# A change to a kernel

A Trainium2 kernel in Tile. Each change is traced through the code before it is run; then its result is given, and at the end why.

## The inputs

From the reference program:

~~~python
D_MODEL = 1024
BATCH = 1
SEQ = 256
DEPTH = 2
MEM_LEN = 256
HG_HEADS = 8
HG_KDIM = 128
HG_VDIM = 128
HG_QK_W = HG_HEADS * HG_KDIM
HG_WIDTH = HG_HEADS * HG_VDIM
HG_CHUNK = 64
MLA_HEADS = 8
MLA_NOPE = 64
MLA_ROPE = 32
MLA_VDIM = 64
MLA_WIDTH = MLA_HEADS * MLA_VDIM
MLA_Q_RANK = 256
MLA_KV_RANK = 128
ROPE_THETA = 10000.0
Q_BLOCK = 128
MEM_HEADS = 4
MEM_HDIM = 128
MEM_WIDTH = MEM_HEADS * MEM_HDIM
MIX_WIDTH = HG_WIDTH + MLA_WIDTH + MEM_WIDTH
IN_SIZES = (HG_QK_W, HG_QK_W, HG_WIDTH, HG_WIDTH,
            MLA_Q_RANK, MLA_KV_RANK, MLA_ROPE, MLA_WIDTH,
            MEM_WIDTH, MEM_WIDTH)
IN_WIDTH = sum(IN_SIZES)
IN_OFFSETS = tuple(int(v) for v in np.cumsum(IN_SIZES)[:-1])
DEEPNORM_ALPHA = (2 * DEPTH) ** 0.25
DEEPNORM_BETA = (8 * DEPTH) ** -0.25
RMS_EPS = 1e-6
LN_EPS = 1e-5
NEG_BIG = -1e30
DEPTH_2 = 1
MIX_WIDTH_2 = D_MODEL
ATTN_WIDTH = MIX_WIDTH_2 // 2
POOL_WIDTH = MIX_WIDTH_2 - ATTN_WIDTH
N_HEADS = 8
HEAD_DIM = ATTN_WIDTH // N_HEADS
def setup_inputs(seed=0):
    out = dict(first_inputs(seed))
    for name, value in second_inputs(seed + 1).items():
        if name != "x":
            out[name + "_2"] = value
    return out
def setup_inputs(seed=0):
    import zlib
    import numpy as np
    out = dict(_drawn_inputs(seed))
    spreads = {}
    factors = {'mem': 5.214,
     'hgrn_lb_logits': 3.47,
     'hgrn_out_norm': 7.725,
     'mla_q_norm': 8.0,
     'mla_kv_norm': 8.0,
     'w_mla_uq': 3.646,
     'w_mla_uk': 4.003,
     'w_mla_uv': 2.78,
     'w_mem_k': 5.885,
     'w_mem_v': 5.088,
     'b_ada_2': 4.083,
     'norm1_g_2': 3.833,
     'norm2_g_2': 2.785}
    for name, (base, spread) in spreads.items():
        noise = np.random.default_rng([zlib.crc32(name.encode()), seed]).standard_normal(out[name].shape)
        drawn = base * np.exp(spread * noise) if base else spread * noise
        out[name] = __import__('jax').numpy.asarray(drawn.astype(out[name].dtype))
    for name, factor in factors.items():
        out[name] = (out[name] * factor).astype(out[name].dtype)
    return out
~~~

## The kernel

This version passes the check below. Parts that the changes do not touch are left out, as marked.

~~~python
import math
import numpy as np
import concourse.bass as bass
import concourse.tile as tile
from concourse import mybir
F = mybir.dt.float32
R = mybir.dt.float32r
I32 = mybir.dt.int32
U32 = mybir.dt.uint32
AF = mybir.ActivationFunctionType
OP = mybir.AluOpType
AX = mybir.AxisListType
NOSYNC = mybir.DependencyInfo(mybir.DependencyClass.NoSync, mybir.DependencyReason.DATA)
PSUM = bass.MemoryType.PSUM
S = 256
D = 1024
NL = 2
ALPHA = (2 * NL) ** 0.25
RMS_EPS = 1e-6
LN_EPS = 1e-5
NEG = -1e30
LEVELS = (128, 64, 32, 16, 8, 4, 2, 1)
POOL_W = (2, 4, 8, 16)
KORD = (0, 1, 3, 2)
OQ, OF, OI, OG, OCQ, OMG, OMQ, OMEMG = 0, 1024, 2048, 3072, 4096, 4512, 5024, 5536
# ... lines 26 to 38 left out
        same = (p[:, None] // (2 * h)) == (p[None, :] // (2 * h))
# ... lines 40 to 63 left out
def _fm(w, c0, n):
    k = w.shape[0] // 128
    return [w[:, c:c + 256].reshape(k, 128, 256).transpose(1, 0, 2).reshape(128, -1) for c in range(c0, c0 + n, 256)]
def _tm(w, c0, n):
    k = w.shape[0] // 128
    out = []
    for c in range(c0, c0 + n, 512):
        a = w[:, c:c + 512].reshape(k, 128, 512).transpose(1, 0, 2)
        out += [a[:, j:j + 4].reshape(128, -1) for j in range(0, k, 4)]
    return out
def pack(inp):
# ... lines 75 to 79 left out
    o["pos"] = g["positions"].reshape(1, S)
    wu, wm, ws = [], [], []
    for l in range(NL):
        w = g["w_in"][l]
# ... lines 84 to 95 left out
        uq = np.concatenate([uq[..., :64].reshape(2, 128, 512), uq[..., 64:].reshape(2, 128, 256)], axis=-1)
        ws.append(np.concatenate([uq.transpose(1, 0, 2).reshape(128, 1536), g["w_mla_uk"][l], g["w_mla_uv"][l]], axis=1))
    o["wu"], o["wm"], o["ws"] = np.stack(wu), np.stack(wm), np.stack(ws)
    o["rows1"] = np.concatenate([g["hgrn_out_norm"], g["mla_q_norm"], g["mla_kv_norm"], g["ln_g"], g["ln_b"]], axis=1)
    o["lbl"] = g["hgrn_lb_logits"].reshape(2, 8, 128).transpose(2, 0, 1)
    cols = [g["c_2"].reshape(8, 128).T, g["norm1_g_2"].reshape(8, 128).T, g["norm2_g_2"].reshape(8, 128).T,
# ... lines 102 to 106 left out
    u = _fm(w2, 0, 1024) + _tm(w2, 1024, 1024)
    wo = g["w_out_2"][0].reshape(2, 4, 128, 2, 512)
    for kg in (1, 0):
        for cg in range(2):
            u.append(wo[kg, :, :, cg].transpose(1, 0, 2).reshape(128, 2048))
    u += _fm(g["peer_wq_2"][0], 0, 2048)
    o["wu2"] = np.stack(u)
    o["ws2"] = np.concatenate([g["pool_w_2"][0].transpose(1, 0, 2).reshape(128, 512),
                               g["peer_subkeys_2"][0].transpose(2, 0, 1).reshape(128, 256)], axis=1)
    pu = g["peer_u_2"][0].reshape(128, 64, 2, 8, 128)
    o["pu"] = pu.transpose(1, 4, 2, 3, 0).reshape(64, 128, 2048)
    o["pv"] = g["peer_v_2"][0].reshape(128, 64, 2048)
    return {k: np.ascontiguousarray(v) for k, v in o.items()}
class Prog:
    def __init__(self, tc, I):
        self.tc, self.nc, self.I = tc, tc.nc, I
        self.along, self.mod = [], {}
    def split(self, raw, n):
        nc = self.nc
        wh = self.wp.tile([128, 1024], R, name="wh")
        wl = self.wp.tile([128, 1024], R, name="wl")
        nc.scalar.activation(wh[:, :n], raw[:, :n], AF.Copy)
        nc.vector.tensor_tensor(wl[:, :n], raw[:, :n], wh[:, :n].bitcast(F), op=OP.subtract)
        return wh, wl
    def load(self, src, n):
        raw = self.wp.tile([128, 1024], F, name="raw")
        self.nc.sync.dma_start(raw[:, :n], src)
        return raw
    def unit(self, src, n=1024):
        return self.split(self.load(src, n), n)
    def half_units(self, src):
        for j in range(2):
            yield self.unit(src[:, j * 1024:(j + 1) * 1024])
            self.tick()
    def tick(self):
        while self.along:
            if next(self.along[0], self) is not self:
                return
            self.along.pop(0)
    def mm3(self, ps, a, b, start, stop):
        mm = self.nc.tensor.matmul
        mm(ps, a[0], b[0], start=start, stop=False)
        mm(ps, a[0], b[1], start=False, stop=False)
        return mm(ps, a[1], b[0], start=False, stop=stop)
    def feature(self, src, xt, pool=None):
        ps = self.bank([128, 2, S], pool)
        us = []
        for kg, u in enumerate(self.half_units(src)):
            us.append([t.rearrange("p (k c) -> p k c", k=4) for t in u])
        for m in range(2):
            for kg in range(2):
                for k in range(4):
                    self.mm3(ps[:, m, :], [t[:, k, m * 128:(m + 1) * 128] for t in us[kg]],
                             [t[:, k, :] for t in xt[kg]], kg == 0 and k == 0, kg == 1 and k == 3)
        return ps
    def bank(self, shape, pool=None):
        return (pool or self.pacc).tile(shape, F, name="bank")
    def token(self, srcs, xt, pool=None):
        ps = [self.bank([128, 512], pool) for _ in range(2)]
        n, last = 0, 4 * len(srcs) - 1
        for kg, src in enumerate(srcs):
            for u in self.half_units(src):
                u = [t.rearrange("p (k c) -> p k c", k=2) for t in u]
                for k in range(2):
                    for tt in range(2):
                        self.mm3(ps[tt], [t[:, n % 4, tt * 128:(tt + 1) * 128] for t in xt[kg]],
                                 [t[:, k, :] for t in u], n == 0, n == last)
                    n += 1
        return ps
    def xt_split(self, dst, ps, j):
        nc = self.nc
        nc.scalar.activation(dst[0][:, 2 * j:2 * j + 2, :], ps, AF.Copy)
        nc.vector.tensor_tensor(dst[1][:, 2 * j:2 * j + 2, :], ps, dst[0][:, 2 * j:2 * j + 2, :].bitcast(F), op=OP.subtract)
    def new_xt(self):
        return [self.xtp.tile([128, 4, S], R, name="xh"), self.xtp.tile([128, 4, S], R, name="xl")]
    def transposed(self, src):
        nc = self.nc
        dst = self.new_xt()
        for j in range(2):
            ps = self.pps.tile([128, 2, S], F, name="bank")
            for k in range(2):
                for tt in range(2):
                    nc.tensor.transpose(ps[:, k, tt * 128:(tt + 1) * 128],
                                        src[:, tt, (2 * j + k) * 128:(2 * j + k + 1) * 128], self.ident)
            self.xt_split(dst, ps, j)
        return dst
    def rstd(self, out, ss, scale, eps):
        self.nc.scalar.activation(out, ss, AF.Ln, scale=scale, bias=eps)
        self.nc.scalar.activation(out, out, AF.Exp, scale=-0.5)
    def silu_gate(self, ps, og=None):
        nc = self.nc
        gg = self.h4.tile([128, 2, 512], F, name="gg", bufs=2)
        for tt in range(2):
            g = gg[:, tt, :]
            nc.scalar.activation(g, ps[tt], AF.Exp, scale=-1.0)
            nc.vector.tensor_scalar(g, g, float(2.0 ** 62), None, op0=OP.min)
            nc.scalar.activation(g, g, AF.Ln, bias=1.0)
            nc.scalar.activation(g, g, AF.Exp, scale=-1.0)
            nc.vector.tensor_tensor(g, ps[tt], g, op=OP.mult)
            if og is not None:
                g3 = g.rearrange("p (h d) -> p h d", h=4)
                nc.vector.tensor_tensor(g3, g3, og[:, None, :].to_broadcast([128, 4, 128]), op=OP.mult)
        return gg
    def hgrn_pair(self, l, pair, psf, psq):
        nc = self.nc
        hs = slice(2 * pair, 2 * pair + 2)
        W = 2 * S
        e = self.h2.tile([128, 2, S], F, name="e")
        t2 = self.h2.tile([128, 2, S], F, name="t2")
        t3 = self.h2.tile([128, 2, S], F, name="d")
        q = self.h2.tile([128, 2, S], F, name="q")
        nc.scalar.activation(e, psf, AF.Exp, scale=-1.0)
        nc.vector.tensor_tensor(q, psq, self.oml[:, l, hs][:, :, None].to_broadcast([128, 2, S]), op=OP.mult)
        nc.vector.tensor_scalar(e, e, float(2.0 ** 62), None, op0=OP.min)
        nc.scalar.activation(t2, e, AF.Ln, bias=1.0)
# ... lines 222 to 230 left out
        at = self.h2.tile([128, 2, 3, 128], F, name="at")
        diag = at[:, :, 0:3:2, :]
        for li, half in enumerate(LEVELS + (0,)):
            if half:
                v = lambda t: t.rearrange("p (n w) -> p n w", w=2 * half)
                dt = self.h2.tile([128, W], F, name="d")
                qk = self.h2.tile([128, W], F, name="qk")
                nb = W // (2 * half)
                nc.vector.tensor_tensor(v(dt), v(b), v(b)[:, :, half - 1:half].to_broadcast([128, nb, 2 * half]), op=OP.subtract)
                nc.scalar.activation(v(dt)[:, :, half:], v(dt)[:, :, half:], AF.Exp)
                nc.scalar.activation(v(dt)[:, :, :half], v(dt)[:, :, :half], AF.Exp, scale=-1.0)
                nc.vector.tensor_tensor(v(qk)[:, :, :half], v(dt)[:, :, :half], v(kpf)[:, :, :half], op=OP.mult)
                nc.vector.tensor_tensor(v(qk)[:, :, half:], v(dt)[:, :, half:], v(qf)[:, :, half:], op=OP.mult)
                st, mv = qk, qk
            else:
                st, mv = kpf, qf
            ps = self.pph.tile([128, 2, 2, 128], F, name="bank")
# ... lines 248 to 254 left out
            if half == 128:
                nc.scalar.activation(at[:, :, 1, :], ps[:, :, 0, :], AF.Copy)
                continue
            mk = self.masks[:, li - 1, :][:, None, None, :].to_broadcast([128, 2, 2, 128])
            if half == 64:
                nc.vector.tensor_tensor(diag, ps, mk, op=OP.mult)
            else:
                nc.vector.copy_predicated(diag, mk.bitcast(I32), ps)
        return at
    def hgrn_out(self, ats, v):
        nc = self.nc
        y = self.h4.tile([128, 2, 512], F, name="y")
        for tt in range(2):
            ps = self.pph.tile([128, 4, 128], F, name="bank")
            for h in range(4):
                at = ats[h // 2]
                vs = [v[:, s, h * 128:(h + 1) * 128] for s in range(2)]
                if tt == 0:
                    nc.tensor.matmul(ps[:, h, :], at[:, h % 2, 0, :], vs[0], start=True, stop=True)
                else:
                    nc.tensor.matmul(ps[:, h, :], at[:, h % 2, 1, :], vs[0], start=True, stop=False)
                    nc.tensor.matmul(ps[:, h, :], at[:, h % 2, 2, :], vs[1], start=False, stop=True)
            sq = self.h2.tile([128, 4, 128], F, name="sq", bufs=1)
            ss = self.sm.tile([128, 4], F, name="ss")
# ... lines 279 to 281 left out
            self.rstd(ss, ss, 1.0 / 128, self.eps6)
            nc.vector.tensor_tensor(yt, ps, ss[:, :, None].to_broadcast([128, 4, 128]), op=OP.mult)
        return y
    def softmax(self, s, nh, nk, src):
        nc = self.nc
        mx = self.sm.tile([128, 4], F, name="mx")
        sm = self.sm.tile([128, 4], F, name="smx")
        nc.vector.tensor_reduce(mx[:, :nh], src, axis=AX.X, op=OP.max, negate=True)
        for h in range(nh):
            nc.scalar.activation(s[:, h, :], src[:, h, :], AF.Exp, bias=mx[:, h:h + 1], accum_out=sm[:, h:h + 1])
        nc.vector.reciprocal(sm[:, :nh], sm[:, :nh])
        return sm
    def p_transposed(self, s, nh, nk, pool):
        nc = self.nc
        kb = nk // 128
        pt = self.h2.tile([128, nh * kb, 128], F, name="pt")
        ps = self.bank([128, nh * kb, 128], pool)
        for h in range(nh):
            for k in range(kb):
                nc.tensor.transpose(ps[:, h * kb + k, :], s[:, h, k * 128:(k + 1) * 128], self.ident)
        nc.scalar.activation(pt, ps, AF.Copy)
        return pt
    def attend(self, tt, heads, nk, score, bias, v, dv, y, pools):
# ... lines 305 to 309 left out
        s = self.h2.tile([128, nh, nk], F, name="s")
        if bias is not None:
            bias(s, ps, heads, tt)
            sm = self.softmax(s, nh, nk, s)
        else:
            sm = self.softmax(s, nh, nk, ps)
        pt = self.p_transposed(s, nh, nk, pools[1])
# ... lines 317 to 322 left out
        y3 = y[:, tt, :].rearrange("p (h d) -> p h d", d=dv)[:, hs, :]
        nc.vector.tensor_tensor(y3, po, sm[:, :nh, None].to_broadcast([128, nh, dv]), op=OP.mult)
    def gated(self, y, gg):
        for tt in range(2):
            self.nc.vector.tensor_tensor(y[:, tt, :], y[:, tt, :], gg[:, tt, :], op=OP.mult)
        return self.transposed(y)
    def mla_qkv(self, l, pm, psk, rows, ws):
        nc = self.nc
        cn = self.ml.tile([128, 2, 384], F, name="cn")
        ss = self.sm.tile([128, 4], F, name="ss")
        sq = self.h2.tile([128, 384], F, name="sq", bufs=1)
# ... lines 334 to 341 left out
        cT = self.ml.tile([128, 3, S], F, name="cT")
        for k in range(3):
            ps = self.pps.tile([128, S], F, name="bank")
# ... lines 345 to 348 left out
        qn = self.ml.tile([128, 4, S], F, name="qn")
        qr = self.ml.tile([128, 2, S], F, name="qr")
        kn = self.ml.tile([128, 4, S], F, name="kn")
        v = self.ml.tile([128, 2, 512], F, name="v")
        for j in range(3):
            ps = self.pps.tile([128, 2, S], F, name="bank")
            for m in range(2):
                for k in range(2):
                    c = k * 768 + (2 * j + m) * 128
                    nc.tensor.matmul(ps[:, m, :], ws[:, c:c + 128], cT[:, k, :], start=k == 0, stop=k == 1)
            if j < 2:
                nc.scalar.activation(qn[:, 2 * j:2 * j + 2, :], ps, AF.Copy, scale=sc)
            else:
                nc.scalar.activation(qr, ps, AF.Copy, scale=sc)
        for j in range(2):
            ps = self.pps.tile([128, 2, S], F, name="bank")
            for m in range(2):
                c = 1536 + (2 * j + m) * 128
                nc.tensor.matmul(ps[:, m, :], ws[:, c:c + 128], cT[:, 2, :], start=True, stop=True)
            nc.scalar.activation(kn[:, 2 * j:2 * j + 2, :], ps, AF.Copy)
        for tt in range(2):
            ps = self.pps.tile([128, 512], F, name="bank")
            nc.tensor.matmul(ps, cT[:, 2, tt * 128:(tt + 1) * 128], ws[:, 2048:2560], start=True, stop=True)
            nc.scalar.activation(v[:, tt, :], ps, AF.Copy)
        ps = self.pps.tile([128, 2, S], F, name="bank")
        nc.tensor.matmul(ps, self.perm, qr, start=True, stop=True)
        tmp = self.h2.tile([128, 2, S], F, name="pt")
        sb = self.sin[:, None, :].to_broadcast([128, 2, S])
        cb = self.cos[:, None, :].to_broadcast([128, 2, S])
        nc.vector.tensor_tensor(tmp, ps, sb, op=OP.mult)
        nc.vector.tensor_tensor(qr, qr, cb, op=OP.mult)
        nc.vector.tensor_tensor(qr, qr, tmp, op=OP.add)
        kr0 = self.h2.tile([32, S], F, name="pt")
        nc.scalar.activation(kr0, psk, AF.Copy)
        ps = self.pps.tile([128, 2, S], F, name="bank")
        nc.tensor.matmul(ps[:, 0, :], self.rep[:32, :], kr0, start=True, stop=True)
        nc.tensor.matmul(ps[:, 1, :], self.reps[:32, :], kr0, start=True, stop=True)
        kr = self.ml.tile([128, S], F, name="kr")
        tk = self.h2.tile([128, S], F, name="pt")
# ... lines 388 to 391 left out
    def mla_attend(self, qkv):
        nc = self.nc
        qn, qr, kn, kr, v = qkv
        y = self.h4.tile([128, 2, 512], F, name="y")
        def score(ps, h, tt, nk):
            a, c = h // 2, (h % 2) * 64
            nc.tensor.matmul(ps, qn[c:c + 64, a, tt * 128:(tt + 1) * 128], kn[c:c + 64, a, :nk], start=True, stop=False)
            a, c = h // 4, (h % 4) * 32
            nc.tensor.matmul(ps, qr[c:c + 32, a, tt * 128:(tt + 1) * 128], kr[c:c + 32, :nk], start=False, stop=True)
        def bias(s, ps, heads, tt):
            n = len(heads)
            d = slice(tt * 128, (tt + 1) * 128)
            nc.vector.tensor_tensor(s[:, :, d], ps[:, :, d], self.causal[:, None, :].to_broadcast([128, n, 128]), op=OP.add)
            if tt:
                nc.vector.tensor_copy(s[:, :, :128], ps[:, :, :128])
# ... lines 407 to 410 left out
    def mem_attend(self, mq, mk, mv):
        nc = self.nc
        y = self.h4.tile([128, 2, 512], F, name="y")
        def score(ps, h, tt, nk):
            nc.tensor.matmul(ps, mq[:, h, tt * 128:(tt + 1) * 128], mk[:, h, :], start=True, stop=True)
        for tt in range(2):
            for h0 in (0, 2):
                self.attend(tt, [h0, h0 + 1], 256, score, None, mv, 128, y, [self.pps] * 3)
        return y
    def mem_kv(self, l):
        nc, I = self.nc, self.I
        mt = []
        for kg in range(2):
            t = self.new_xt()
            raw = self.load(I["memT"][:, 4 * kg:4 * kg + 4, :].rearrange("p k t -> p (k t)"), 1024)
            f = [a.rearrange("p k t -> p (k t)") for a in t]
            nc.scalar.activation(f[0], raw, AF.Copy)
            nc.vector.tensor_tensor(f[1], raw, f[0].bitcast(F), op=OP.subtract)
            mt.append(t)
        mk = self.ml.tile([128, 4, S], F, name="mk")
        mv = self.ml.tile([128, 2, 512], F, name="mv")
        for j in range(2):
            ps = self.feature(I["wu"][l, j], mt, self.pps)
            nc.scalar.activation(mk[:, 2 * j:2 * j + 2, :], ps, AF.Copy)
        ps = self.token([I["wu"][l, 2], I["wu"][l, 3]], mt, self.pps)
        for tt in range(2):
            nc.scalar.activation(mv[:, tt, :], ps[tt], AF.Copy)
        return mk, mv
    def misc(self, l, xt):
        ps = [self.pacc.tile([128, 512], F, name="bank") for _ in range(2)]
        pk = self.pacc.tile([32, S], F, name="bank")
        us = []
        for kg in range(2):
            for j in range(2):
                u = self.unit(self.I["wm"][l, kg][:, j * 832:(j + 1) * 832], 832)
                u = [t[:, :832].rearrange("p (k c) -> p k c", k=2) for t in u]
                for k in range(2):
                    n = 4 * kg + 2 * j + k
                    for tt in range(2):
                        self.mm3(ps[tt][:, :384], [t[:, n % 4, tt * 128:(tt + 1) * 128] for t in xt[kg]],
                                 [t[:, k, :384] for t in u], n == 0, n == 7)
                    self.mm3(pk, [t[:, k, 384:416] for t in u], [t[:, n % 4, :] for t in xt[kg]], n == 0, n == 7)
        return ps, pk
    def layer(self, l, x, xt, mem):
        nc, I = self.nc, self.I
        W = I["wu"][l]
        rows = self.h4.tile([128, 512], F, name="rowsa", bufs=1)
        nc.sync.dma_start(rows, I["rows1"][l:l + 1, 0:512].to_broadcast([128, 512]))
        ws = self.ml.tile([128, 2560], F, name="ws")
        nc.sync.dma_start(ws, I["ws"][l])
        lnr = self.ml.tile([128, 2, 1024], F, name="lnr")
        nc.sync.dma_start(lnr.rearrange("p a b -> p (a b)"), I["rows1"][l:l + 1, 512:2560].to_broadcast([128, 2048]))
        pm, pk = self.misc(l, xt)
        qkv = self.mla_qkv(l, pm, pk, rows, ws)
        n = 4
        ats, vs, gs, ys = [], [], [], {}
        def pair(j):
            nonlocal n
            pf = self.feature(W[n], xt)
            pq = self.feature(W[n + 1], xt)
            n += 2
            ats.append(self.hgrn_pair(l, j, pf, pq))
        def tok():
            nonlocal n
            n += 2
            return self.token([W[n - 2], W[n - 1]], xt)
        def values():
            pi = tok()
            v = self.h4.tile([128, 2, 512], F, name="hv", bufs=1)
            for tt in range(2):
                nc.scalar.activation(v[:, tt, :], pi[tt], AF.Copy)
            vs.append(v)
# ... lines 483 to 488 left out
        pair(2)
        ys[0] = self.gated(y0, gs[0])
        values()
        pair(3)
        y1 = self.hgrn_out(ats[2:], vs[1])
        mq = self.ml.tile([128, 4, S], F, name="mq")
        for j in range(2):
            ps = self.feature(W[n], xt)
            n += 1
            nc.scalar.activation(mq[:, 2 * j:2 * j + 2, :], ps, AF.Copy, scale=1.0 / math.sqrt(128))
        y3 = self.mem_attend(mq, mem[0], mem[1])
        gs.append(self.silu_gate(tok(), rows[:, 0:128]))
        ys[1] = self.gated(y1, gs[1])
        ys[3] = self.gated(y3, self.silu_gate(tok()))
        ys[2] = self.gated(y2, self.silu_gate(tok()))
        nxt = None
        self.along += [self.ada(p, self.h4, "y") for p in ((0, 4) if l == 0 else (1, 2))]
        po = [[self.pacc.tile([128, 512], F, name="bank") for _ in range(2)] for _ in range(2)]
        for i, kg in enumerate(KORD):
            if i == 2 and l + 1 < NL:
                nxt = self.mem_kv(l + 1)
            for cg in range(2):
                for j, u in enumerate(self.half_units(W[n])):
                    u = [t.rearrange("p (k c) -> p k c", k=2) for t in u]
                    for k in range(2):
                        for tt in range(2):
                            self.mm3(po[tt][cg], [t[:, 2 * j + k, tt * 128:(tt + 1) * 128] for t in ys[kg]],
                                     [t[:, k, :] for t in u], i == 0 and j == 0 and k == 0, i == 3 and j == 1 and k == 1)
                n += 1
        for tt in range(2):
            xs = x[:, tt, :]
            st = self.sm.tile([128, 2, 6], F, name="bst")
            ag = self.sm.tile([128, 2], F, name="bag")
            for cg in range(2):
                c = slice(cg * 512, (cg + 1) * 512)
                nc.vector.scalar_tensor_tensor(xs[:, c], xs[:, c], float(ALPHA), po[tt][cg], op0=OP.mult, op1=OP.add)
                nc.vector.bn_stats(st[:, cg, :], xs[:, c])
            nc.vector.bn_aggr(ag, st.rearrange("p a b -> p (a b)"))
            self.rstd(ag[:, 1:2], ag[:, 1:2], 1.0, self.eps5)
            nc.vector.scalar_tensor_tensor(xs, xs, ag[:, 0:1], lnr[:, 0, :], op0=OP.subtract, op1=OP.mult)
            nc.vector.scalar_tensor_tensor(xs, xs, ag[:, 1:2], lnr[:, 1, :], op0=OP.mult, op1=OP.add)
        return nxt
    def x_transposed(self, x):
        return [self.transposed(x[:, :, kg * 512:(kg + 1) * 512]) for kg in range(2)]
    def setup(self, cp, c0):
        nc, I = self.nc, self.I
        ca = cp.tile([128, 1540], F, name="ca")
        nc.sync.dma_start(ca, I["ca"][:, 128:1668])
        self.ident = c0.tile([128, 128], F, name="ident")
        nc.sync.dma_start(self.ident, I["ca"][:, 0:128])
        self.rep, self.reps = ca[:, 0:128], ca[:, 128:256]
        self.perm, self.causal = ca[:, 256:384], ca[:, 384:512]
        self.masks = ca[:, 512:1536].rearrange("p (m t) -> p m t", m=8)
        cols = ca[:, 1536:1540]
        eps = c0.tile([128, 2], F, name="eps")
# ... lines 544 to 546 left out
        self.smask = cp.tile([128, 2 * S], F, name="smask")
        nc.vector.memset(self.smask, 1.0)
        nc.vector.memset(self.smask[:, 0:2 * S:S], 0.0)
        pi_ = self.h2.tile([128, S], I32, name="pi_", tag="e")
        nc.sync.dma_start(pi_, I["pos"].to_broadcast([128, S]))
        ang = self.h2.tile([128, S], F, name="ang", tag="q")
        nc.vector.tensor_copy(ang, pi_)
        nc.vector.tensor_scalar(ang, ang, cols[:, 0:1], None, op0=OP.mult)
        self.cos = cp.tile([128, S], F, name="cos")
        self.sin = cp.tile([128, S], F, name="sin")
        tmp = self.h2.tile([128, S], F, name="tmpr", tag="t2")
# ... lines 558 to 576 left out
        self.tc.add_manual_dep(self.pin.ins, last.ins.name, NOSYNC, reason="the set is loaded behind the sines")
        nc.vector.tensor_scalar(self.sin, self.sin, cols[:, 1:2], None, op0=OP.mult)
        lg = cp.tile([128, 2, 8], F, name="lg")
        nc.sync.dma_start(lg, I["lbl"])
        mx = cp.tile([128, 8], F, name="lgm")
        nc.vector.tensor_tensor(mx, lg[:, 0, :], lg[:, 1, :], op=OP.max)
        nc.vector.tensor_tensor(lg, lg, mx[:, None, :].to_broadcast([128, 2, 8]), op=OP.subtract)
        ex = nc.scalar.activation(lg, lg, AF.Exp)
        self.tc.add_manual_dep(ex.ins, self.pin.ins.name, NOSYNC, reason="the set holds both functions")
        nc.vector.tensor_tensor(mx, lg[:, 0, :], lg[:, 1, :], op=OP.add)
        nc.vector.reciprocal(mx, mx)
        nc.vector.tensor_tensor(lg, lg, mx[:, None, :].to_broadcast([128, 2, 8]), op=OP.mult)
        self.lb = cp.tile([128, 2, 8], F, name="lb")
        self.oml = cp.tile([128, 2, 8], F, name="oml")
# ... lines 591 to 593 left out
        nc.vector.tensor_scalar(self.oml, self.lb, -1.0, 1.0, op0=OP.mult, op1=OP.add)
    def ada_setup(self, mo):
        nc, I = self.nc, self.I
        self.c2 = mo.tile([128, 76], F, name="c2")
        nc.sync.dma_start(self.c2, I["cols2"])
        sc = mo.tile([128, 8], F, name="sc")
        c = self.c2[:, 0:8]
        nc.scalar.activation(sc, c, AF.Exp, scale=-1.0)
        nc.vector.tensor_scalar(sc, sc, float(2.0 ** 62), None, op0=OP.min)
        nc.scalar.activation(sc, sc, AF.Ln, bias=1.0)
        nc.scalar.activation(sc, sc, AF.Exp, scale=-1.0)
        nc.vector.tensor_tensor(sc, sc, c, op=OP.mult)
        self.sc = sc
        self.mcol = mo.tile([128, 48], F, name="mcol")
        self.ones = mo.tile([128, 1], F, name="ones")
        nc.vector.memset(self.ones, 1.0)
    def ada(self, part, pool, tag):
        nc, I = self.nc, self.I
        acc = pool.tile([128, 1024], F, name="macc", tag=tag)
        for k in range(8):
            raw = self.load(I["wada"][part, k], 1024)
            if k == 0:
                nc.vector.tensor_scalar(acc, raw, self.sc[:, 0:1], None, op0=OP.mult)
            else:
                nc.vector.scalar_tensor_tensor(acc, raw, self.sc[:, k:k + 1], acc, op0=OP.mult, op1=OP.add)
            if k < 7:
                yield
        ps = self.pps.tile([128, 8], F, name="bank")
        for n in range(8):
            nc.tensor.matmul(ps[:, n:n + 1], acc[:, n * 128:(n + 1) * 128], self.ones, start=True, stop=True)
        c = slice(8 * part, 8 * part + 8)
        nc.vector.tensor_tensor(self.mcol[:, c], ps, self.c2[:, 28 + 8 * part:36 + 8 * part], op=OP.add)
        if part in (1, 4):
            g = self.c2[:, 8:16] if part == 1 else self.c2[:, 16:24]
            nc.vector.tensor_scalar(self.mcol[:, c], self.mcol[:, c], 1.0, None, op0=OP.add)
            nc.vector.tensor_tensor(self.mcol[:, c], self.mcol[:, c], g, op=OP.mult)
        self.mod[part] = self.mcol[:, c]
        yield
    def rows_of(self, col, pool, name):
        nc = self.nc
        row = pool.tile([128, 1024], F, name=name, bufs=1)
        for h in range(2):
            ps = self.pps.tile([128, 4, 128], F, name="bank")
            for n in range(4):
                nc.tensor.matmul(ps[:, n, :], col[:, 4 * h + n:4 * h + n + 1].to_broadcast([128, 128]), self.ident, start=True, stop=True)
            nc.scalar.activation(row[:, h * 512:(h + 1) * 512], ps.rearrange("p a b -> p (a b)"), AF.Copy)
        return row
    def norm_transposed(self, x, scale, shift, pool, tmp):
        nc = self.nc
        ss = self.sm.tile([128, 2], F, name="nss")
        xn = tmp.tile([128, 2, D], F, name="xn")
        for tt in range(2):
            nc.scalar.activation(xn[:, tt, :], x[:, tt, :], AF.Square, accum_out=ss[:, tt:tt + 1])
            self.rstd(ss[:, tt:tt + 1], ss[:, tt:tt + 1], 1.0 / D, self.eps6)
            nc.vector.tensor_scalar(xn[:, tt, :], x[:, tt, :], ss[:, tt:tt + 1], None, op0=OP.mult)
        out = []
        for kg in range(2):
            dst = [pool.tile([128, 4, S], R, name=f"{n}{kg}") for n in ("nh", "nl")]
            for j in range(2):
                ps = self.pps.tile([128, 2, S], F, name="bank")
                for k in range(2):
                    f = 4 * kg + 2 * j + k
                    for tt in range(2):
                        nc.tensor.transpose(ps[:, k, tt * 128:(tt + 1) * 128], xn[:, tt, f * 128:(f + 1) * 128], self.ident)
                t = tmp.tile([128, 2, S], F, name="nt", bufs=2)
                for k in range(2):
                    f = 4 * kg + 2 * j + k
                    nc.scalar.activation(t[:, k, :], ps[:, k, :], AF.Identity, scale=scale[:, f:f + 1], bias=shift[:, f:f + 1])
                self.xt_split(dst, t, j)
            out.append(dst)
        return out
    def dilated(self, hp, qT, kT, v):
        nc = self.nc
        y = hp.tile([128, 2, 512], F, name="y2")
        def score(ps, h, tt, nk):
            a, c = h // 2, (h % 2) * 64
            nc.tensor.matmul(ps, qT[c:c + 64, a, tt * 128:(tt + 1) * 128], kT[c:c + 64, a, :nk], start=True, stop=True)
        def bias(s, ps, heads, tt):
            c = slice(128, 384) if tt else slice(0, 128)
            nc.vector.tensor_tensor(s, ps, self.alibi[:, heads[0]:heads[1] + 1:2, c], op=OP.add)
        for tt in range(2):
            for h in (0, 1, 4, 5):
                self.attend(tt, [h, h + 2], (tt + 1) * 128, score, bias, v, 64, y, [self.pacc, self.pph, self.pps])
        return y
    def block2(self, x):
        nc, I, tc = self.nc, self.I, self.tc
        W = I["wu2"]
        with tc.tile_pool(name="b2", bufs=1) as bp:
            self.h2 = bp
            cb = bp.tile([128, 2816], F, name="cb")
            nc.sync.dma_start(cb, I["cb"][:, 0:2816])
            band = cb[:, 0:2048].rearrange("p (g s t) -> p g s t", g=4, s=2)
            dist, lcnt = cb[:, 2048:2432], cb[:, 2432:2816]
            self.alibi = bp.tile([128, 8, 384], F, name="alibi")
            for h in range(8):
                nc.vector.scalar_tensor_tensor(self.alibi[:, h, :], dist, -float(2.0 ** -(h + 1)), lcnt, op0=OP.mult, op1=OP.add)
            wp = bp.tile([128, 512], F, name="wpool")
            nc.sync.dma_start(wp, I["ws2"][:, 0:512])
            ht = self.norm_transposed(x, self.mod[1], self.mod[0], bp, bp)
            qT = bp.tile([128, 4, S], F, name="q2")
            kT = bp.tile([128, 4, S], F, name="k2")
            for j in range(4):
                ps = self.feature(W[j], ht)
                nc.scalar.activation((qT, kT)[j // 2][:, 2 * (j % 2):2 * (j % 2) + 2, :], ps, AF.Copy, scale=0.125 if j < 2 else 1.0)
            v = bp.tile([128, 2, 512], F, name="v2")
            u = bp.tile([128, 2, 512], F, name="u2")
            for dst, j in ((v, 4), (u, 6)):
                ps = self.token([W[j], W[j + 1]], ht)
                for tt in range(2):
                    nc.scalar.activation(dst[:, tt, :], ps[tt], AF.Copy)
            ya = self.dilated(bp, qT, kT, v)
            yp = [bp.tile([128, 4, S], R, name=n) for n in ("yph", "ypl")]
            for j in range(2):
                ps = self.pps.tile([128, 2, S], F, name="bank")
                for g in range(2):
                    for s in range(2):
                        nc.tensor.matmul(ps[:, g, :], u[:, s, (2 * j + g) * 128:(2 * j + g + 1) * 128], band[:, 2 * j + g, s, :],
                                         start=s == 0, stop=s == 1)
                mx = bp.tile([128, 2, S], F, name="mixed", bufs=2)
                nc.scalar.activation(mx, ps, AF.Copy)
                ps = self.pps.tile([128, 2, S], F, name="bank")
                for g in range(2):
                    nc.tensor.matmul(ps[:, g, :], wp[:, (2 * j + g) * 128:(2 * j + g + 1) * 128], mx[:, g, :], start=True, stop=True)
                mx = bp.tile([128, 2, S], F, name="mixed", bufs=2)
                nc.vector.tensor_tensor(mx, ps, self.c2[:, 24 + 2 * j:26 + 2 * j][:, :, None].to_broadcast([128, 2, S]), op=OP.mult)
                self.xt_split(yp, mx, j)
            self.xtp = bp
            yt = {0: self.transposed(ya), 1: yp}
            g1 = self.rows_of(self.mod[2], bp, "g1")
            po = [[self.pacc.tile([128, 512], F, name="bank") for _ in range(2)] for _ in range(2)]
            n = 8
            for i, kg in enumerate((1, 0)):
                for cg in range(2):
                    for j, w in enumerate(self.half_units(W[n])):
                        w = [t.rearrange("p (k c) -> p k c", k=2) for t in w]
                        for k in range(2):
                            for tt in range(2):
                                self.mm3(po[tt][cg], [t[:, 2 * j + k, tt * 128:(tt + 1) * 128] for t in yt[kg]],
                                         [t[:, k, :] for t in w], i == 0 and j == 0 and k == 0, i == 1 and j == 1 and k == 1)
                    n += 1
            for tt in range(2):
                for cg in range(2):
                    c = slice(cg * 512, (cg + 1) * 512)
                    t = bp.tile([128, 512], F, name="res", bufs=2)
                    nc.vector.tensor_tensor(t, po[tt][cg], g1[:, c], op=OP.mult)
                    nc.vector.tensor_tensor(x[:, tt, c], x[:, tt, c], t, op=OP.add)
    def topk(self, vals, idx, src, nseg):
        v = self.nc.vector
        for g in range(nseg):
            for r in range(2):
                c = slice(8 * r, 8 * r + 8)
                v.max(out=vals[:, g, c], in_=src[:, g, :])
                v.max_index(out=idx[:, g, c], in_max=vals[:, g, c], in_values=src[:, g, :])
                if r == 0:
                    v.match_replace(out=src[:, g, :], in_to_replace=vals[:, g, c], in_values=src[:, g, :], imm_value=-3.0e38)
    def route(self, tp, s, tt, iota, sel):
        nc = self.nc
        sv = tp.tile([128, 16, 16], F, name="sv")
        si = tp.tile([128, 16, 16], U32, name="si")
        self.topk(sv, si, s, 16)
        sif = tp.tile([128, 16, 16], F, name="sif")
        nc.vector.tensor_copy(sif, si)
        cand = tp.tile([128, 8, 16, 16], F, name="cand")
        nc.vector.tensor_tensor(cand, sv[:, 0:16:2, :, None].to_broadcast([128, 8, 16, 16]),
                                sv[:, 1:16:2, None, :].to_broadcast([128, 8, 16, 16]), op=OP.add)
        tv = tp.tile([128, 8, 16], F, name="tv")
        tpos = tp.tile([128, 8, 16], U32, name="tpos")
        self.topk(tv, tpos, cand.rearrange("p h a b -> p h (a b)"), 8)
        out = tp.tile([128, 3, 128], F, name="out3")
        gate = out[:, 2, :].rearrange("p (h k) -> p h k", h=8)
        nc.vector.tensor_tensor(gate, tv, tv[:, :, 0:1].to_broadcast([128, 8, 16]), op=OP.subtract)
        nc.scalar.activation(gate, gate, AF.Exp)
        z = tp.tile([128, 8], F, name="z")
        nc.vector.tensor_reduce(z, gate, axis=AX.X, op=OP.add)
        nc.vector.reciprocal(z, z)
        nc.vector.tensor_tensor(gate, gate, z[:, :, None].to_broadcast([128, 8, 16]), op=OP.mult)
        ab = tp.tile([128, 2, 128], U32, name="ab")
        pf = tpos.rearrange("p h k -> p (h k)")
        nc.vector.tensor_scalar(ab[:, 0, :], pf, 4, None, op0=OP.logical_shift_right)
        nc.vector.tensor_scalar(ab[:, 1, :], pf, 15, None, op0=OP.bitwise_and)
        abf = tp.tile([128, 2, 128], F, name="abf")
        nc.vector.tensor_copy(abf, ab)
        eq = tp.tile([128, 128, 16], F, name="eq")
        for p in range(2):
            nc.vector.tensor_tensor(eq, abf[:, p, :, None].to_broadcast([128, 128, 16]),
                                    iota[:, None, 0:16].to_broadcast([128, 128, 16]), op=OP.is_equal)
            e4 = eq.rearrange("p (h k) c -> p h k c", h=8)
            nc.vector.tensor_tensor(e4, e4, sif[:, p:16:2, None, :].to_broadcast([128, 8, 16, 16]), op=OP.mult)
            nc.vector.tensor_reduce(out[:, p, :], eq, axis=AX.X, op=OP.add)
        ps = self.pph.tile([128, 3, 128], F, name="bank")
# ... lines 784 to 786 left out
    def peer(self, x, O):
        nc, I, tc = self.nc, self.I, self.tc
        W = I["wu2"]
        NJ = 128
        with tc.tile_pool(name="pa", bufs=1) as pa:
            iota = pa.tile([128, 128], F, name="iota")
            nc.sync.dma_start(iota, I["cb"][:, 2816:2944])
            sel = pa.tile([128, 3, S], F, name="sel")
            bufs = [pa.tile([128, NJ // 2, S], F, name="ga0")]
            hp = tc.alloc_tile_pool(name="hp", bufs=1, side="right")
            tp = tc.alloc_tile_pool(name="tp", bufs=1, side="right")
            ht = self.norm_transposed(x, self.mod[4], self.mod[3], hp, tp)
            sk = tp.tile([128, 2, 128], F, name="sk")
            nc.sync.dma_start(sk.rearrange("p a b -> p (a b)"), I["ws2"][:, 512:768])
            s = [tp.tile([128, 16, 128], F, name=f"s{t}") for t in range(2)]
            for hh in range(4):
                qs = []
                for h in (2 * hh, 2 * hh + 1):
                    ps = self.feature(W[12 + h], ht)
                    q = tp.tile([128, 2, S], F, name="pq", bufs=2)
                    nc.scalar.activation(q, ps, AF.Copy)
                    qs.append(q)
                for tt in range(2):
                    ps = self.pph.tile([128, 4, 128], F, name="bank")
# ... lines 811 to 813 left out
            def hidden(j2):
                ps = self.pps.tile([128, 2, S], F, name="bank")
                for jj in range(2):
                    u = [t.rearrange("p (k i) -> p k i", k=8) for t in self.unit(I["pu"][j2][:, jj * 1024:(jj + 1) * 1024])]
                    for k in range(8):
                        self.mm3(ps[:, jj, :], [t[:, k, :] for t in u], [t[:, k % 4, :] for t in ht[k // 4]], k == 0, k == 7)
                b = bufs[j2 // 32]
                nc.scalar.activation(b[:, 2 * (j2 % 32):2 * (j2 % 32) + 2, :], ps, AF.Gelu)
# ... lines 822 to 826 left out
            with tc.tile_pool(name="pb", bufs=1) as pb:
                bufs.append(pb.tile([128, NJ // 2, S], F, name="ga1"))
                for j2 in range(32, 64):
                    hidden(j2)
                oh = tc.alloc_tile_pool(name="oh", bufs=2, side="right")
                for g in range(S // 4):
                    t0 = slice(4 * g, 4 * g + 4)
                    a = oh.tile([128, 4, 128], F, name="oa")
                    b = oh.tile([128, 4, 128], F, name="ob")
                    ib = iota[:, None, :].to_broadcast([128, 4, 128])
                    nc.vector.tensor_tensor(a, ib, sel[:, 0, t0, None].to_broadcast([128, 4, 128]), op=OP.is_equal)
                    nc.vector.tensor_tensor(b, ib, sel[:, 1, t0, None].to_broadcast([128, 4, 128]), op=OP.is_equal)
                    ps = self.pacc.tile([128, 4, 128], F, name="bank")
                    for t in range(4):
                        nc.scalar.activation(a[:, t, :], a[:, t, :], AF.Copy, scale=sel[:, 2, 4 * g + t:4 * g + t + 1])
                        nc.tensor.matmul(ps[:, t, :], a[:, t, :], b[:, t, :], start=True, stop=True)
                    for hb in range(2):
                        d = bufs[hb][:, :, t0]
                        nc.vector.tensor_tensor(d, d, ps[:, :, hb * 64:(hb + 1) * 64].rearrange("p t j -> p j t"), op=OP.mult)
                oh.release()
                hp.release()
                with tc.tile_pool(name="vp", bufs=2, side="right") as vp:
                    po = [[self.pacc.tile([128, 512], F, name="bank") for _ in range(2)] for _ in range(2)]
                    self.along = [self.ada(5, vp, "res")]
                    for j2 in range(64):
                        ga = bufs[j2 // 32][:, 2 * (j2 % 32):2 * (j2 % 32) + 2, :]
                        gh = vp.tile([128, 2, S], R, name="gh")
                        gl = vp.tile([128, 2, S], R, name="gl")
                        nc.scalar.activation(gh, ga, AF.Copy)
                        nc.vector.tensor_tensor(gl, ga, gh.bitcast(F), op=OP.subtract)
                        for jj in range(2):
                            w = self.unit(I["pv"][:, j2, jj * 1024:(jj + 1) * 1024])
                            self.tick()
                            for tt in range(2):
                                for cg in range(2):
                                    self.mm3(po[tt][cg], [t[:, jj, tt * 128:(tt + 1) * 128] for t in (gh, gl)],
                                             [t[:, cg * 512:(cg + 1) * 512] for t in w], j2 == 0 and jj == 0, j2 == 63 and jj == 1)
                    g2 = self.rows_of(self.mod[5], vp, "g2")
                    fg = vp.tile([128, D], F, name="fg", bufs=1)
                    nc.sync.dma_start(fg, I["rows2"][0:1, 2048:3072].to_broadcast([128, D]))
                    for tt in range(2):
                        t = vp.tile([128, D], F, name="res")
                        for cg in range(2):
                            c = slice(cg * 512, (cg + 1) * 512)
                            nc.vector.tensor_tensor(t[:, c], po[tt][cg], g2[:, c], op=OP.mult)
                        nc.vector.tensor_tensor(t, t, x[:, tt, :], op=OP.add)
                        ss = self.sm.tile([128, 2], F, name="nss")
                        nc.scalar.activation(x[:, tt, :], t, AF.Square, accum_out=ss[:, 0:1])
                        self.rstd(ss[:, 0:1], ss[:, 0:1], 1.0 / D, self.eps6)
                        nc.vector.scalar_tensor_tensor(t, t, ss[:, 0:1], fg, op0=OP.mult, op1=OP.mult)
                        nc.sync.dma_start(O["out"][tt * 128:(tt + 1) * 128, :], t)
def body(tc, I, O, stop=None):
    nc = tc.nc
    p = Prog(tc, I)
    with tc.tile_pool(name="c0", bufs=1) as c0, tc.tile_pool(name="wp", bufs=3) as wp, \
            tc.tile_pool(name="pacc", bufs=4, space=PSUM) as pacc, tc.tile_pool(name="pps", bufs=2, space=PSUM) as pps, \
            tc.tile_pool(name="pph", bufs=2, space=PSUM) as pph, \
            tc.tile_pool(name="xp", bufs=1) as xp, tc.tile_pool(name="sm", bufs=4) as sm:
        p.wp, p.pacc, p.pps, p.pph, p.sm = wp, pacc, pps, pph, sm
        x = xp.tile([128, 2, D], F, name="x")
        with tc.tile_pool(name="mo", bufs=1) as mo:
            with tc.tile_pool(name="cp", bufs=1) as cp, tc.tile_pool(name="xtp", bufs=4) as xtp, tc.tile_pool(name="h4", bufs=3) as h4, \
                    tc.tile_pool(name="h2", bufs=2) as h2, tc.tile_pool(name="ml", bufs=1) as ml:
                p.xtp, p.h4, p.h2, p.ml = xtp, h4, h2, ml
                nc.sync.dma_start(x, I["x"])
                p.setup(cp, c0)
                p.ada_setup(mo)
                p.along = [p.ada(3, h4, "y")]
                mem = p.mem_kv(0)
                for l in range(NL):
                    mem = p.layer(l, x, p.x_transposed(x), mem)
                    if stop == l + 1:
                        nc.sync.dma_start(O["out"].rearrange("(a p) d -> p a d", p=128), x)
                        return
            p.block2(x)
            if stop == 3:
                nc.sync.dma_start(O["out"].rearrange("(a p) d -> p a d", p=128), x)
                return
            p.peer(x, O)
def kernel(**inputs):
    import concourse.bacc as bacc
    from concourse.bass_utils import run_bass_kernel_spmd
    nc = bacc.Bacc("TRN2", target_bir_lowering=False, num_devices=1)
    arrays, args = {}, {}
    for name, a in pack(inputs).items():
        arrays[f"in_{name}_dram"] = a
        args[name] = nc.dram_tensor(f"in_{name}_dram", a.shape, mybir.dt.from_np(a.dtype), kind="ExternalInput").ap()
    out = nc.dram_tensor("out_0_dram", (S, D), F, kind="ExternalOutput").ap()
# ... lines 915 to 919 left out
~~~

## The check

Each version is built for the chip and then run in the instruction-level simulator with its race detector on. The run must end, and the outputs must be finite and agree with the reference within bounds. A version can fail by a data race, a semaphore race, a deadlock, NaN or inf, wrong values, a read of memory that it has not written, or a refusal by the build. The simulator fills memory that was never written with NaN and refuses most reads of bytes that still belong to an earlier tile. Tile gives a tile its slot at its first write; tiles of one tag take their slots in the order in which the code first writes them, while other ready work may be reordered; a deadlock over slots is found when the kernel is built.

## Change 1, to the kernel above

~~~diff
--- before.py
+++ after.py
@@ -120,7 +120,7 @@
 class Prog:
     def __init__(self, tc, I):
         self.tc, self.nc, self.I = tc, tc.nc, I
-        self.along, self.mod = [], {}
+        self.along, self.mod, self.ticks = [], {}, 0
     def split(self, raw, n):
         nc = self.nc
         wh = self.wp.tile([128, 1024], R, name="wh")
@@ -139,9 +139,10 @@
             yield self.unit(src[:, j * 1024:(j + 1) * 1024])
             self.tick()
     def tick(self):
-        while self.along:
-            if next(self.along[0], self) is not self:
-                return
+        self.ticks += 1
+        if self.ticks % 2:
+            return
+        if self.along and next(self.along[0], self) is self:
             self.along.pop(0)
     def mm3(self, ps, a, b, start, stop):
         mm = self.nc.tensor.matmul
@@ -502,7 +503,10 @@
         ys[3] = self.gated(y3, self.silu_gate(tok()))
         ys[2] = self.gated(y2, self.silu_gate(tok()))
         nxt = None
-        self.along += [self.ada(p, self.h4, "y") for p in ((0, 4) if l == 0 else (1, 2))]
+        if l == 0:
+            self.along = [self.ada0]
+        else:
+            self.along = [self.ada(2, self.h4, "y")]
         po = [[self.pacc.tile([128, 512], F, name="bank") for _ in range(2)] for _ in range(2)]
         for i, kg in enumerate(KORD):
             if i == 2 and l + 1 < NL:
@@ -515,6 +519,7 @@
                             self.mm3(po[tt][cg], [t[:, 2 * j + k, tt * 128:(tt + 1) * 128] for t in ys[kg]],
                                      [t[:, k, :] for t in u], i == 0 and j == 0 and k == 0, i == 3 and j == 1 and k == 1)
                 n += 1
+        self.drain()
         for tt in range(2):
             xs = x[:, tt, :]
             st = self.sm.tile([128, 2, 6], F, name="bst")
@@ -629,6 +634,14 @@
             nc.vector.tensor_tensor(self.mcol[:, c], self.mcol[:, c], g, op=OP.mult)
         self.mod[part] = self.mcol[:, c]
         yield
+    def ada_parts(self, parts, pool, tag):
+        for part in parts:
+            yield from self.ada(part, pool, tag)
+    def drain(self):
+        for g in self.along:
+            for _ in g:
+                pass
+        self.along = []
     def rows_of(self, col, pool, name):
         nc = self.nc
         row = pool.tile([128, 1024], F, name=name, bufs=1)
@@ -690,6 +703,7 @@
             wp = bp.tile([128, 512], F, name="wpool")
             nc.sync.dma_start(wp, I["ws2"][:, 0:512])
             ht = self.norm_transposed(x, self.mod[1], self.mod[0], bp, bp)
+            self.along = [self.ada_parts((3, 4), bp, "macc")]
             qT = bp.tile([128, 4, S], F, name="q2")
             kT = bp.tile([128, 4, S], F, name="k2")
             for j in range(4):
@@ -719,6 +733,7 @@
                 self.xt_split(yp, mx, j)
             self.xtp = bp
             yt = {0: self.transposed(ya), 1: yp}
+            self.drain()
             g1 = self.rows_of(self.mod[2], bp, "g1")
             po = [[self.pacc.tile([128, 512], F, name="bank") for _ in range(2)] for _ in range(2)]
             n = 8
@@ -891,8 +906,10 @@
                 nc.sync.dma_start(x, I["x"])
                 p.setup(cp, c0)
                 p.ada_setup(mo)
-                p.along = [p.ada(3, h4, "y")]
+                p.ada0 = p.ada_parts((0, 1), h4, "y")
+                p.along = [p.ada0]
                 mem = p.mem_kv(0)
+                p.along = []
                 for l in range(NL):
                     mem = p.layer(l, x, p.x_transposed(x), mem)
                     if stop == l + 1:
~~~

### Trace

1. The diff, hunk by hunk.
- `__init__`: adds the counter `self.ticks`, starting at 0.
- `tick`: advances `along[0]` on even counts only, and after a pop does not step the next generator.
- `layer`, before `po`: l=0 sets `along = [self.ada0]`, l=1 sets `along = [self.ada(2, self.h4, "y")]`. Touches h4 tag "y", wp tag "raw", pps tag "bank", `mcol`.
- `layer`, after the KORD loop: `self.drain()`.
- New `ada_parts` (chains `ada` generators) and `drain` (runs them to the end).
- `block2`: `along = [self.ada_parts((3, 4), bp, "macc")]`, a new tag "macc" in bp (bufs=1), [128, 1024] F.
- `block2`: `self.drain()` before `rows_of(self.mod[2], ...)`.
- `body`: `ada0 = ada_parts((0, 1), h4, "y")` rides `mem_kv(0)`, then `p.along = []`.

2. Ticks in `mem_kv(0)`. `half_units` ticks once after each of its two yields. Two `feature` calls give 4 ticks and `token` with two sources gives 4, so `ticks` runs 1 to 8. Steps happen at 2, 4, 6, 8. One `ada` part needs 8 steps: k=0..6 each end at `yield`, and the eighth does k=7, the eight matmuls and the `mcol` write. Four steps cover k=0, 1, 2, 3. Tick 2 runs `acc = pool.tile([128, 1024], F, name="macc", tag=tag)` and its first write `tensor_scalar(acc, raw, self.sc[:, 0:1], ...)`. In the passing version all 8 ticks stepped, so `ada(3)` finished inside `mem_kv(0)` and its acc was free before layer 0. Now part 0 stops at k=3 with acc half summed.

3. When is that acc read again? `p.along = []` follows `mem_kv(0)`, and `along` stays empty until `self.along = [self.ada0]`, which stands after `ys[2] = self.gated(y2, ...)`. The k=4 `scalar_tensor_tensor(acc, raw, ..., acc, ...)` is therefore traced in the output projection of layer 0, and the last reader of acc is the matmul set at k=7. So acc holds one of the three slots of tag "y" in `h4` (`bufs=3`) from `mem_kv(0)` through the whole mixing part of layer 0.

4. Who else takes tag "y"? `hgrn_out`, `mla_attend` and `mem_attend` each call `self.h4.tile([128, 2, 512], F, name="y")`, so they share the tag. All are 4 KiB a partition, equal to acc, so the slot size is unchanged. The lines that make `y0` and `y2` (483 to 488) are left out. The printed lines still fix this much: `y0` is last read at `ys[0] = self.gated(y0, gs[0])`, `y2` is not assigned in any printed line and is last read at the final `gated`, so it is traced before `pair(2)`. The order of first writes is acc, then y0 and y2 in some order, then `y1 = self.hgrn_out(ats[2:], vs[1])`, then `y3 = self.mem_attend(...)`.

5. Slots by hand. acc takes slot A. y0 and y2 take B and C. y0 is released after `gated(y0)`, and y1 takes its slot. At y3 the holders are acc, y2 and y1. In the passing version the holders were y2 and y1, and y3 took the third slot, which matches `bufs=3` exactly. Now the first write of y3, `tensor_tensor(y3, po, sm[...])` in `attend`, has no free slot and needs one of the three released.

6. Can y1 be released without y3? Its last readers are in `ys[1] = self.gated(y1, gs[1])`, which needs `gs[1] = self.silu_gate(tok(), rows[:, 0:128])`. Tile may move ready work ahead, so these resources are tested.
- `tok()` uses wp units and two pacc banks. The `mq` features release theirs at the `AF.Copy`, so these are obtainable.
- `gg` has `bufs=2`. gs[0] is released at `gated(y0)`, so a slot is free.
- The multiply `tensor_tensor(y, y, gg)` is in place and needs no slot.
- `self.transposed(y)` takes `self.pps.tile([128, 2, S], F, name="bank")`. `mem_attend` passes `[self.pps] * 3`, so its score, transpose and `po` banks all carry pps tag "bank", with two slots.

`mem_attend` makes four `attend` calls, all traced before `gated(y1)`. Tiles of one tag are first written in code order, so the transpose banks of y1 come after every bank of those four calls. The `po` allocation (317 to 322) is left out, but `pools` holds only pps, and `po` is read by the blocked write of y3. The first call's `po` keeps one slot. The second call can cycle score and transpose banks through the other slot at best, and its `po` then stays too, since it also writes y3. Both slots are then held, the third call gets no bank, and the transposes of y1 queue behind it. y1 is not released.

7. Can y2 be released? `ys[2] = self.gated(y2, ...)` also ends in `transposed`, whose pps banks are later still in the same tag order. It is blocked the same way.

8. Can acc be released early? k=4..7 each need a "raw" tile, and the last step needs `ps = self.pps.tile([128, 8], F, name="bank")`. That bank is traced after all the `gated` transposes, so it also queues behind `mem_attend`. The matmuls reading acc cannot run. The cycle is closed: y3 needs a "y" slot, each of the three holders needs a pps bank ordered after banks that only y3's write frees.

9. Remaining places, briefly. In layer 0's projection there are 16 ticks plus 8 from `mem_kv(1)`, so 12 steps, which is 4 for part 0 and 8 for part 1; `drain` catches any rest. Layer 1 has 16 ticks, 8 steps for part 2. `mod[0]` and `mod[1]` are set before `norm_transposed` in `block2`, `mod[2]` before `rows_of`, and `mod[3]`, `mod[4]` by the `drain` before `peer` reads them. In bp, tag "macc" has one slot: part 3's acc is released at its matmuls before part 4's first write. It adds 4 KiB to bp. In `peer`, 128 ticks give 64 steps, against 8 needed for `mod[5]`. No new operand type or engine appears.

10. Weighing. The slot cycle of steps 5 to 8 lies in layer 0, holds on every schedule because it rests on first-write order within two tags, and comes before anything in `block2`. A space refusal from the 4 KiB in bp is only possible and unshown. The weak link is that y2's creation is left out, though its late reader and the exact fit of three slots are printed. The forecast is a deadlock over slots, found when the kernel is built.

Verdict before the run: it deadlocks (chance of passing: 7 in 100).

### Result

The version deadlocked.

~~~text
DeadlockException: Deadlock detected!
Tile lnr_3249 (needed by I-3250, InstDMACopy from kernel.py::463) is waiting for a slot of tag 'lnr' (without tag= or offset=, a tile's tag is its name) of pool 'ml' (bufs=1); all of that tag's slots are held by lnr_422.
Tile y_2222 (needed by I-2245, InstTensorTensor from kernel.py::325) is waiting for a slot of tag 'y' (without tag= or offset=, a tile's tag is its name) of pool 'h4' (bufs=3); all of that tag's slots are held by macc_186, y_2068, y_848.
Tile bank_2269 (needed by I-2270, InstMatmult from kernel.py::416) is waiting for a slot of tag 'bank' (without tag= or offset=, a tile's tag is its name) of pool 'pps' (bufs=2); all of that tag's slots are held by bank_2240, bank_2263.
Tile wh_2767 (needed by I-2769, InstActivation from kernel.py::128) is waiting for a slot of tag 'wh' (without tag= or offset=, a tile's tag is its name) of pool 'wp' (bufs=3); all of that tag's slots are held by wh_2710, wh_2728, wh_2749.
Tile raw_2811 (needed by I-2812, InstDMACopy from kernel.py::133) is waiting for a slot of tag 'raw' (without tag= or offset=, a tile's tag is its name) of pool 'wp' (bufs=3); all of that tag's slots are held by raw_2765, raw_2798, raw_2804.
If the tiles on a line above must be live at the same time, raise bufs= for their tag or give some of them another tag.
  line 932, in kernel: with tile.TileContext(nc) as tc:
~~~

## Trying a fix

Steps 3 to 8 found it: y_2222 is y3, macc_186 is part 0's half-summed acc, y_2068 and y_848 are the attention outputs; bank_2269 waits behind bank_2240 and bank_2263. Replacing `p.along = []` by a drain of part 0 frees the slot without adding space.

~~~diff
--- before.py
+++ after.py
@@ -505,5 +505,5 @@
         nxt = None
         if l == 0:
-            self.along = [self.ada0]
+            self.along = [self.ada(1, self.h4, "y")]
         else:
             self.along = [self.ada(2, self.h4, "y")]
@@ -907,8 +907,7 @@
                 p.setup(cp, c0)
                 p.ada_setup(mo)
-                p.ada0 = p.ada_parts((0, 1), h4, "y")
-                p.along = [p.ada0]
+                p.along = [p.ada(0, h4, "y")]
                 mem = p.mem_kv(0)
-                p.along = []
+                p.drain()
                 for l in range(NL):
                     mem = p.layer(l, x, p.x_transposed(x), mem)
~~~

Part 0 runs four steps in `mem_kv(0)` and four in the drain, so no acc crosses layer 0's mixing. Part 1 starts after every `gated`; its eighth step falls on the last token tick of `mem_kv(1)`, where the passing `mem_kv(0)` also finished a part. The first scope gains no tile. The remaining risk is block2, whose new `macc` adds 4 KiB; parts 3 and 4 follow each other in its one slot. Chance of passing: 90 in 100.

The patched version passed the check.

The patched version passed, so the slot cycle is gone and the 4 KiB of "macc" in `bp` fits; it was not run on a chip. The try calls y_2068 and y_848 the attention outputs, which is wrong for the first: y_2068 is y1, the output of `hgrn_out`, and y_848 is y2. The patch cures the fault: acc is finished before layer 0 needs three "y" slots. It gives up part 0's ride through layer 0's projection, since its last four steps now run in one drain after `mem_kv(0)`. The printed code shows no other place to mend.

## Why change 1 failed

The rule is Tile's ordering, stated with the check: tiles of one tag are first written in code order, so a holder cannot be released if its release needs a tile of a second tag that queues behind tiles for which no slot comes free until the blocked write has run. Before the change all 8 ticks of `mem_kv(0)` stepped, so `ada(3)` finished there and gave its slot back. The build stops while the instructions are being ordered, so no program exists and nothing reaches a chip.

The trace in hindsight. The forecast was right. Step 5 decided it by counting acc, y2 and y1 as the holders when y3 needs a slot, and steps 6 to 8 closed the cycle through the two `pps` slots; these steps hold. Steps 4 and 6 rested on left-out lines: the creation of `y0` and `y2`, and the `po` allocation in `attend`. The message supports both readings. The space doubt of step 10 over "macc" in `bp` is settled by the patched version, which keeps that tile and passed.

To carry over. When a change slows or parks a generator that holds a tile under a shared tag, count the steps it really gets and list that tag's live tiles at the tightest point against `bufs`. Then test whether each holder's release needs a tile of another tag that comes later in code order than the blocked tile's own work, and whether that work, while blocked, uses up the slots of that other tag. With a slot left over for the later tile and all the tiles before it, a holder can still be released.
